# A change to a kernel

A Trainium2 kernel in Tile for eight cores. Each change is traced through the code before it is run; then its result is given, and at the end why.

## The inputs

From the reference program:

~~~python
D_MODEL = 1024
BATCH = 1
SEQ = 256
DEPTH = 2
N_A_LAYERS = max(1, DEPTH // 2)
N_B_LAYERS = DEPTH - N_A_LAYERS
D_RNN = D_MODEL
N_RG_BLOCKS = 8
RG_BW = D_RNN // N_RG_BLOCKS
CONV_WIDTH = 4
RG_C = 8.0
N_HEADS = 8
HEAD_DIM = 128
D_ATTN = N_HEADS * HEAD_DIM
MOBA_BLOCK = 256
MOBA_TOPK = 3
Q_CHUNK = 64
ROPE_THETA = 10000.0
EPS = 1e-6
NEG_INF = -1e30
kernel_name = "hawk_moba_yoco_hybrid"
_drawn_inputs = setup_float32
def setup_float32(seed: int = 0) -> dict:
    key = jax.random.key(0)
    ks = jax.random.split(key, 24)
    f32 = jnp.float32
    nA, nB = N_A_LAYERS, N_B_LAYERS
    def nrm(k, shape, scale):
        return jax.random.normal(k, shape, f32) * scale
    x = jax.random.normal(ks[0], (BATCH, SEQ, D_MODEL), f32)
    a_norm = 1.0 + nrm(ks[1], (nA, D_MODEL), 0.02)
    a_in_w = nrm(ks[2], (nA, D_MODEL, 2 * D_RNN), D_MODEL ** -0.5)
    a_conv_w = nrm(ks[3], (nA, CONV_WIDTH, D_RNN), CONV_WIDTH ** -0.5)
    a_conv_b = nrm(ks[4], (nA, D_RNN), 0.02)
    a_r_w = nrm(ks[5], (nA, N_RG_BLOCKS, RG_BW, RG_BW), RG_BW ** -0.5)
    a_r_b = nrm(ks[6], (nA, D_RNN), 0.02)
    a_i_w = nrm(ks[7], (nA, N_RG_BLOCKS, RG_BW, RG_BW), RG_BW ** -0.5)
    a_i_b = nrm(ks[8], (nA, D_RNN), 0.02)
    a_c = jax.random.uniform(ks[9], (nA, D_RNN), f32, 0.9, 0.999)
    a_base = a_c ** (1.0 / RG_C)
    a_lambda = jnp.log(a_base) - jnp.log1p(-a_base)
    a_out_w = nrm(ks[10], (nA, D_RNN, D_MODEL), D_RNN ** -0.5)
    kv_norm = 1.0 + nrm(ks[11], (D_MODEL,), 0.02)
    kv_w = nrm(ks[12], (D_MODEL, 2 * D_ATTN), D_MODEL ** -0.5)
    k_norm = 1.0 + nrm(ks[13], (HEAD_DIM,), 0.02)
    b_norm = 1.0 + nrm(ks[14], (nB, D_MODEL), 0.02)
    b_in_w = nrm(ks[15], (nB, D_MODEL, 2 * D_ATTN), D_MODEL ** -0.5)
    q_norm = 1.0 + nrm(ks[16], (nB, HEAD_DIM), 0.02)
    b_out_w = nrm(ks[17], (nB, D_ATTN, D_MODEL), D_ATTN ** -0.5)
    return {"x": x, "a_norm": a_norm, "a_in_w": a_in_w, "a_conv_w": a_conv_w, "a_conv_b": a_conv_b,
            "a_r_w": a_r_w, "a_r_b": a_r_b, "a_i_w": a_i_w, "a_i_b": a_i_b, "a_lambda": a_lambda,
            "a_out_w": a_out_w, "kv_norm": kv_norm, "kv_w": kv_w, "k_norm": k_norm,
            "b_norm": b_norm, "b_in_w": b_in_w, "q_norm": q_norm, "b_out_w": b_out_w}
def setup_float32(seed=0):
    import zlib
    import numpy as np
    out = dict(_drawn_inputs(seed))
    spreads = {}
    factors = {'a_norm': 6.02,
     'a_r_b': 8.0,
     'a_i_b': 8.0,
     'kv_norm': 8.0,
     'k_norm': 8.0,
     'b_norm': 8.0,
     'q_norm': 8.0}
    for name, (base, spread) in spreads.items():
        noise = np.random.default_rng([zlib.crc32(name.encode()), seed]).standard_normal(out[name].shape)
        drawn = base * np.exp(spread * noise) if base else spread * noise
        out[name] = __import__('jax').numpy.asarray(drawn.astype(out[name].dtype))
    for name, factor in factors.items():
        out[name] = (out[name] * factor).astype(out[name].dtype)
    return out
def setup_inputs():
    return {k: jnp.asarray(v).astype(jnp.bfloat16) for k, v in setup_float32(0).items()}
~~~

## The kernel

This version passes the check below.

~~~python
import math
import numpy as np
import concourse.bass as bass
from concourse import mybir
BF = mybir.dt.bfloat16
HF = mybir.dt.float16
F32 = mybir.dt.float32
AF = mybir.ActivationFunctionType
ALU = mybir.AluOpType
P = 128
EPS = 1e-6
NEG = -1e30
RG_C = 8.0
SYNC = mybir.DependencyInfo(mybir.DependencyClass.Sync, mybir.DependencyReason.DATA)
def input_shard_spec():
    c = ("core_a", "core_b", "hbm")
    return {
        "a_conv_w": (None, None, c),
        "a_conv_b": (None, c),
        "a_r_w": (None, c, None, None),
        "a_r_b": (None, c),
        "a_i_w": (None, c, None, None),
        "a_i_b": (None, c),
        "a_lambda": (None, c),
        "a_out_w": (None, None, c),
        "b_out_w": (None, None, c),
    }
def rope_table():
    half = 64
    inv = 10000.0 ** (-np.arange(half, dtype=np.float32) / np.float32(half))
    ang = inv[:, None].astype(np.float32) * np.arange(256, dtype=np.float32)[None, :]
    ang = np.concatenate([ang, ang], axis=0)
    return np.stack([np.cos(ang), np.sin(ang)], axis=1).astype(np.float16)
def kernel(tc, ins, outs):
    nc = tc.nc
    tab_d = nc.inline_tensor(rope_table(), name="rope_tab")
    with tc.tile_pool(name="sb", bufs=1) as sb, tc.tile_pool(
        name="ps", bufs=1, space=bass.MemoryType.PSUM
    ) as pp:
        with tc.manual_schedule():
            body(tc, nc, ins, outs[0], tab_d, sb, pp)
def body(tc, nc, ins, out, tab_d, sb, pp):
    def ps(bank, shape, dt=F32):
        return pp.tile(shape, dt, name="ps_" + bank, tag=bank)
    def st(shape, dt, name):
        return sb.tile(shape, dt, name=name)
    V, S, G, PE, SY = nc.vector, nc.scalar, nc.gpsimd, nc.tensor, nc.sync
    x = ins["x"]
    y = [st([P, P], HF, f"y{t}") for t in range(2)]
    yg = [st([P, 8, P], HF, f"yg{t}") for t in range(2)]
    x2b = [st([P, P], HF, f"x2b{t}") for t in range(2)]
    x2g = [st([P, 8, P], HF, f"x2g{t}") for t in range(2)]
    og = [st([P, m], HF, f"og{i}") for i, m in enumerate((P, 64, 64))]
    ogg = [st([P, 8, m], HF, f"ogg{i}") for i, m in enumerate((P, 64, 64))]
    ob = [st([m, P], BF, f"ob{i}") for i, m in enumerate((P, 64, 64))]
    obg = [st([m, 8, P], BF, f"obg{i}") for i, m in enumerate((P, 64, 64))]
    bufs = yg + x2g + ogg + obg
    xt = [st([P, 1024], BF, f"x{t}") for t in range(2)]
    wA = st([P, 2, 8, P], BF, "wA")
    prmA = st([8, P], BF, "prmA")
    prmT = st([4, P], BF, "prmT")
    prmL = st([1, P], BF, "prmL")
    prmB = st([3, P], BF, "prmB")
    prmC = st([18, P], BF, "prmC")
    rw = st([P, 2, P], BF, "rw")
    wAo = st([P, 8, P], BF, "wAo")
    wBo = st([P, 8, P], BF, "wBo")
    W4r = st([P, 4, 8, P], BF, "W4r")
    W4 = st([P, 4, 8, P], HF, "W4")
    tab = st([P, 2, 256], HF, "tab")
    wa_src = ins["a_in_w"][0].rearrange("(k p) n -> p k n", p=P)
    kv_src = ins["kv_w"].rearrange("(k p) n -> p k n", p=P)
    b_src = ins["b_in_w"][0].rearrange("(k p) n -> p k n", p=P)
    ident = st([P, P], BF, "ident")
    mask = st([P, P], BF, "mask")
    rot = st([P, P], BF, "rot")
    idh = st([P, P], HF, "idh")
    ones = st([P, P], BF, "ones")
    onef = st([P, 1], F32, "onef")
    epsb = st([P, 1], F32, "epsb")
    eps2 = st([P, 1], F32, "eps2")
    xbn = st([P, 4 + 256], HF, "xbn")
    wrm = st([P, 512], BF, "wrm")
    G.dma_start(prmA[:], ins["a_norm"][0].rearrange("(k p) -> k p", p=P))
    for h in range(2):
        hs_ = slice(512 * h, 512 * h + 512)
        SY.dma_start(xt[0][:, hs_], x[0, 0:P, hs_])
    SY.dma_start(xt[1][:], x[0, P : 2 * P, :])
    S.preload_act_table_set("natural_log_exp_and_others")
    acol = S.partition_id() * P
    for h in range(2):
        ks = slice(4 * h, 4 * h + 4)
        S.dma_start(wA[:, 0, ks], wa_src[:, ks, bass.ds(acol, P)])
    SY.dma_start(prmT[:], ins["a_conv_w"][0])
    col = SY.partition_id() * P
    SY.dma_start(rw[:, 0], ins["a_r_w"][0, 0])
    SY.dma_start(wA[:, 1, 0:4], wa_src[:, 0:4, bass.ds(col + 1024, P)])
    SY.dma_start(rw[:, 1], ins["a_i_w"][0, 0])
    SY.dma_start(wA[:, 1, 4:8], wa_src[:, 4:8, bass.ds(col + 1024, P)])
    SY.dma_start(W4r[:, 0], kv_src[:, :, bass.ds(col, P)])
    SY.dma_start(prmC[0:8], ins["kv_norm"].rearrange("(k p) -> k p", p=P))
    SY.dma_start(prmC[8:16], ins["b_norm"][0].rearrange("(k p) -> k p", p=P))
    SY.dma_start(prmC[16:17], ins["k_norm"][:].unsqueeze(0))
    SY.dma_start(prmC[17:18], ins["q_norm"][:, :])
    SY.dma_start(tab[:], tab_d[:, :, :])
    SY.dma_start(W4r[:, 1], b_src[:, :, bass.ds(col, P)])
    SY.dma_start(wAo[:], ins["a_out_w"][0].rearrange("(k p) n -> p k n", p=P))
    SY.dma_start(W4r[:, 2], b_src[:, :, bass.ds(col + 1024, P)])
    G.memset(ident[:], 0.0)
    G.affine_select(
        ident[:], ident[:], pattern=[[-1, P]], base=0, channel_multiplier=1,
        compare_op=ALU.not_equal, fill=1.0,
    )
    G.dma_start(prmL[:], ins["a_lambda"][:, :])
    for row, nm in enumerate(("a_conv_b", "a_r_b", "a_i_b")):
        G.dma_start(prmB[row : row + 1], ins[nm][:, :])
    G.memset(mask[:], 0.0)
    G.affine_select(
        mask[:], mask[:], pattern=[[-1, P]], base=0, channel_multiplier=1,
        compare_op=ALU.is_ge, fill=NEG,
    )
    G.memset(rot[:], 0.0)
    G.affine_select(
        rot[:], rot[:], pattern=[[-1, P]], base=-64, channel_multiplier=1,
        compare_op=ALU.not_equal, fill=-1.0,
    )
    G.affine_select(
        rot[:], rot[:], pattern=[[-1, P]], base=64, channel_multiplier=1,
        compare_op=ALU.not_equal, fill=1.0,
    )
    identf = st([P, P], F32, "identf")
    V.memset(ones[:], 1.0)
    V.memset(wrm[:], 0.0)
    V.memset(onef[:], 1.0)
    V.memset(epsb[:], EPS)
    V.memset(eps2[:], EPS * EPS)
    V.memset(xbn[:, 0:4], 0.0)
    V.tensor_copy(idh[:], ident[:])
    V.tensor_copy(identf[:], ident[:])
    wps = ps("h", [P, 512])
    def warm(n, w=512):
        for _ in range(n):
            PE.matmul(wps[:, 0:w], ones[:], wrm[:, 0:w], start=True, stop=True)
    warm(4)
    an = st([P, 8], BF, "an")
    xT = st([P, 8, 2, P], HF, "xT")
    ss = st([P, 3], F32, "ss")
    junk = st([P, 1024], BF, "junk")
    xp = [[ps("bcde"[2 * t + h], [P, 4, P], BF) for h in range(2)] for t in range(2)]
    for k in range(8):
        PE.transpose(xp[0][k // 4][:, k % 4], xt[0][:, k * P : (k + 1) * P], ident[:])
        if k == 3:
            anp = ps("a", [P, 8], BF)
            PE.transpose(anp[:], prmA[:], ident[0:8, 0:8])
    for k in range(8):
        PE.transpose(xp[1][k // 4][:, k % 4], xt[1][:, k * P : (k + 1) * P], ident[:])
    prT = ps("f", [P, 4], BF)
    PE.transpose(prT[:], prmT[:], ident[0:4, 0:4])
    def evac(t, h):
        ks = slice(4 * h, 4 * h + 4)
        V.tensor_tensor(
            xT[:, ks, t], xp[t][h][:], an[:, ks].unsqueeze(2).to_broadcast([P, 4, P]), ALU.mult
        )
    taps = st([P, 4], F32, "taps")
    rwk = st([P, 3, 4, P], HF, "rwk")
    V.tensor_copy(an[:], anp[:])
    evac(0, 0)
    evac(0, 1)
    S.activation(junk[:, 0:512], xt[0][:, 0:512], AF.Square, accum_out=ss[:, 0:1])
    S.activation(junk[:, 512:1024], xt[0][:, 512:1024], AF.Square, accum_out=ss[:, 2:3])
    S.activation(junk[:], xt[1][:], AF.Square, accum_out=ss[:, 1:2])
    evac(1, 0)
    V.tensor_copy(taps[:], prT[:])
    evac(1, 1)
    for k in range(4):
        G.tensor_scalar(rwk[:, 2, k], ident[:], taps[:, k : k + 1], None, ALU.mult)
    ssb = ps("a", [P, 2, P])
    for t, cols in ((0, (0, 2)), (1, (1,))):
        for c in cols:
            PE.matmul(
                ssb[:, t], ss[:, c : c + 1].to_broadcast([P, P]), identf[:],
                start=c == cols[0], stop=c == cols[-1],
            )
    lam_ps = ps("b", [P, 1], BF)
    PE.transpose(lam_ps[:], prmL[:], ident[0:1, 0:1])
    rbc = st([P, 2, P], F32, "rbc")
    S.activation(rbc[:], ssb[:], AF.Ln, scale=1.0 / 1024, bias=epsb[:])
    S.activation(rbc[:], rbc[:], AF.Exp, scale=-0.5)
    xb_ps = ps("g", [P, 2, P])
    for t in range(2):
        for k in range(8):
            PE.matmul(xb_ps[:, t], wA[:, 0, k], xT[:, k, t], start=k == 0, stop=k == 7)
    prB = ps("f", [P, 3], BF)
    PE.transpose(prB[:], prmB[:], ident[0:3, 0:3])
    for k in range(2):
        V.tensor_scalar(rwk[:, 0, k], rw[:, 0], taps[:, k : k + 1], None, ALU.mult)
    lam = st([P, 1], F32, "lam")
    lr = st([P, 1], F32, "lr")
    sp4 = st([P, 1], F32, "sp4")
    sm4 = st([P, 1], F32, "sm4")
    V.tensor_scalar(lr[:], lam_ps[:], -RG_C / 2, 0.0, ALU.mult, ALU.max)
    V.scalar_tensor_tensor(lam[:], lr[:], 4 / RG_C, lam_ps[:], ALU.mult, ALU.add)
    S.activation(lam[:], lam[:], AF.Exp, scale=-1.0)
    S.activation(lam[:], lam[:], AF.Ln, bias=1.0)
    S.preload_act_table_set("exp_and_others")
    V.tensor_tensor(
        xbn[:, 4:260].rearrange("p (t f) -> p t f", t=2), xb_ps[:], rbc[:], ALU.mult
    )
    for k in range(2, 4):
        V.tensor_scalar(rwk[:, 0, k], rw[:, 0], taps[:, k : k + 1], None, ALU.mult)
    prh = st([P, 1], BF, "prh")
    rib = st([P, 3], F32, "rib")
    V.tensor_copy(prh[:], prB[:, 0:1])
    V.tensor_copy(rib[:], prB[:])
    V.scalar_tensor_tensor(sp4[:], lam[:], RG_C / 2, lr[:], ALU.mult, ALU.add)
    V.tensor_scalar(sm4[:], sp4[:], -1.0, None, ALU.mult)
    g_ps = ps("d", [P, 2, P])
    ri_ps = ps("b", [P, 256])
    ii_ps = ps("c", [P, 256])
    cv_ps = ps("e", [P, 256])
    gb_ps = ps("a", [P, 2])
    for k in range(4):
        PE.matmul(g_ps[:], wA[:, 1, k], xT[:, k], start=k == 0, stop=False)
    for k in range(4):
        PE.matmul(ri_ps[:], rwk[:, 0, k], xbn[:, 1 + k : 257 + k], start=k == 0, stop=k == 3)
    for g in range(2):
        PE.matmul(gb_ps[:, g : g + 1], rw[:, g], prh[:], start=True, stop=True)
    gb = st([P, 2], F32, "gb")
    V.tensor_tensor(gb[:], gb_ps[:], rib[:, 1:3], ALU.add)
    V.tensor_scalar(gb[:], gb[:], 0.5, None, ALU.mult)
    for k in range(4):
        V.tensor_scalar(rwk[:, 1, k], rw[:, 1], taps[:, k : k + 1], None, ALU.mult)
    for k in range(4):
        PE.matmul(ii_ps[:], rwk[:, 1, k], xbn[:, 1 + k : 257 + k], start=k == 0, stop=k == 3)
    for k in range(4, 8):
        PE.matmul(g_ps[:], wA[:, 1, k], xT[:, k], start=False, stop=k == 7)
    for k in range(4):
        PE.matmul(cv_ps[:], rwk[:, 2, k], xbn[:, 1 + k : 257 + k], start=k == 0, stop=k == 3)
    prC = ps("f", [P, 18], BF)
    PE.transpose(prC[:], prmC[:], ident[0:18, 0:18])
    with tc.collective(
        replica_groups=[list(range(8))], shared_outs=[b[:] for b in bufs], sems=10
    ) as cc:
        def gather(i, dst, src):
            inc = cc.remote_dma_broadcast_einops(
                dst[:], src[:], remote_sem=cc.sems[i], repeat="R p f -> S p R f"
            )
            cc.wait_inc(cc.sems[i], inc, acquire=[dst[:]])
        gn = st([P, 2, P], F32, "gn")
        tr = st([P, 256], F32, "tr")
        a = st([P, 256], F32, "a")
        tl = st([P, 256], F32, "tl")
        w = st([P, 256], F32, "w")
        ti = st([P, 256], F32, "ti")
        tg = st([P, 2, P], F32, "tg")
        bt = st([P, 256], F32, "bt")
        hs = st([P, 256], F32, "hs")
        S.activation(tr[:], ri_ps[:], AF.Tanh, bias=gb[:, 0:1], scale=0.5)
        S.activation(a[:], tr[:], AF.Exp, bias=sm4[:], scale=sm4[:])
        S.activation(tl[:], tr[:], AF.Tanh, bias=sp4[:], scale=sp4[:])
        S.activation(ti[:], ii_ps[:], AF.Tanh, bias=gb[:, 1:2], scale=0.5)
        V.tensor_tensor(gn[:], g_ps[:], rbc[:], ALU.mult)
        S.activation(tg[:], gn[:], AF.Tanh, scale=0.5)
        S.preload_act_table_set("sqrt_and_others")
        V.tensor_tensor(w[:], a[:], a[:], ALU.mult)
        V.scalar_tensor_tensor(w[:], w[:], 1.0, tl[:], ALU.add, ALU.mult)
        for t in range(2):
            tt = slice(t * P, (t + 1) * P)
            S.activation(w[:, tt], w[:, tt], AF.Sqrt, scale=1.0 / 16)
        S.preload_act_table_set("natural_log_exp_and_others")
        V.tensor_scalar(bt[:], cv_ps[:], rib[:, 0:1], None, ALU.add)
        V.scalar_tensor_tensor(bt[:], ti[:], 1.0, bt[:], ALU.add, ALU.mult)
        V.scalar_tensor_tensor(gn[:], tg[:], 1.0, gn[:], ALU.add, ALU.mult)
        prc = st([P, 18], F32, "prc")
        V.tensor_copy(prc[:], prC[:])
        V.tensor_scalar(prc[:, 17:18], prc[:, 17:18], 1.0 / math.sqrt(P), None, ALU.mult)
        def foldv(z, k, c0):
            V.tensor_scalar(W4[:, z, k], W4r[:, z, k], prc[:, c0 + k : c0 + k + 1], None, ALU.mult)
        def foldg(z, k, c0):
            G.tensor_scalar(W4[:, z, k], W4r[:, z, k], prc[:, c0 + k : c0 + k + 1], None, ALU.mult)
        def folds(z, k, c0):
            S.activation(W4[:, z, k], W4r[:, z, k], AF.Copy, scale=prc[:, c0 + k : c0 + k + 1])
        for k in range(4):
            foldg(0, k, 0)
        warm(8)
        pcol = PE.partition_id() * P
        x2p = [ps("eg"[t], [P, P]) for t in range(2)]
        for t in range(2):
            PE.matmul(x2p[t][:], xt[t][:, bass.ds(pcol, P)], ident[:], start=True, stop=False)
        warm(8)
        for t in range(2):
            tt = slice(t * P, (t + 1) * P)
            V.tensor_tensor(bt[:, tt], bt[:, tt], w[:, tt], ALU.mult)
            V.tensor_tensor_scan(
                hs[:, tt], a[:, tt], bt[:, tt],
                0.0 if t == 0 else hs[:, t * P - 1 : t * P], ALU.mult, ALU.add,
            )
            yi = V.tensor_tensor(y[t][:], hs[:, tt], gn[:, t], ALU.mult)
            gather(t, yg[t], y[t])
        d = SY.dma_start(W4r[:, 3, 0:4], kv_src[:, 0:4, bass.ds(col + 1024, P)])
        tc.add_manual_dep(d.ins, yi.ins.name, SYNC, reason="send first")
        CG = st([P, 2, 256], F32, "CG")
        SG = st([P, 2, 256], F32, "SG")
        for z in range(2):
            for T, c in ((CG, 0), (SG, 1)):
                S.activation(T[:, z], tab[:, c], AF.Copy, scale=prc[:, 16 + z : 17 + z])
        for k in range(4, 8):
            foldv(0, k, 0)
        for k in range(8):
            foldv(1, k, 8)
        for k in range(3):
            foldg(2, k, 8)
        for k in range(3, 8):
            foldv(2, k, 8)
        for t in range(2):
            for k in range(8):
                PE.matmul(x2p[t][:], wAo[:, k], yg[t][:, k], start=False, stop=k == 7)
            if t == 0:
                warm(2)
            xi = S.copy(x2b[t][:], x2p[t][:])
            gather(2 + t, x2g[t], x2b[t])
        d = SY.dma_start(W4r[:, 3, 4:8], kv_src[:, 4:8, bass.ds(col + 1024, P)])
        tc.add_manual_dep(d.ins, xi.ins.name, SYNC, reason="send first")
        SY.dma_start(wBo[:], ins["b_out_w"][0].rearrange("(k p) n -> p k n", p=P))
        def pair(shape, dt, nm):
            return [st(shape, dt, f"{nm}{t}") for t in range(2)]
        sq = pair([P, 8, P], HF, "sq")
        usq = pair([P, 2, P], BF, "usq")
        t1 = pair([P, 2, P], HF, "t1")
        t2 = pair([P, 2, P], HF, "t2")
        mes = pair([P, P], BF, "mes")
        rr = pair([P, 2, P], F32, "rr")
        rxb = pair([P, P], F32, "rxb")
        kqn = pair([P, 2, P], HF, "kqn")
        ve = pair([P, P], HF, "ve")
        gx = pair([P, P], F32, "gx")
        ge = pair([P, P], F32, "ge")
        gs = pair([P, P], F32, "gs")
        mx = pair([P, 1], F32, "mx")
        den = pair([P, 1], F32, "den")
        rd = pair([P, 1], F32, "rd")
        rx = pair([P, 1], F32, "rx")
        pr = pair([P, 2, P], HF, "pr")
        dp = pair([P, P], HF, "dp")
        pT = pair([P, 2, P], HF, "pT")
        kq = [[None, None], [None, None]]
        ms, un, rp, gp, vp, sc, pp_, op = ([None, None] for _ in range(8))
        def mm_kq(t, z):
            kq[t][z] = ps(('ba', 'ce')[t][z], [P, P])
            for k in range(8):
                PE.matmul(kq[t][z][:], W4[:, z, k], x2g[t][:, k], start=k == 0, stop=k == 7)
        def do_sq(t):
            V.tensor_tensor(sq[t][:], x2g[t][:], x2g[t][:], ALU.mult)
        def mm_ms(t):
            ms[t] = ps('gb'[t], [P, P])
            for k in range(8):
                PE.matmul(ms[t][:], ones[:], sq[t][:, k], start=k == 0, stop=k == 7)
        def do_mes(t, E):
            if E is S:
                S.activation(mes[t][:], ms[t][:], AF.Identity, scale=EPS / 1024, bias=eps2[:])
            else:
                V.tensor_scalar(mes[t][:], ms[t][:], EPS / 1024, EPS * EPS, ALU.mult, ALU.add)
        def do_usq(t, z):
            S.activation(usq[t][:, z], kq[t][z][:], AF.Square)
        def do_t(t, z, dst, T):
            V.tensor_tensor(dst[t][:, z], kq[t][z][:], T[:, z, t * P : (t + 1) * P], ALU.mult)
        def mm_una(t):
            un[t] = ps('hg'[t], [P, 2, P])
            PE.matmul(un[t][:], ones[:], usq[t][:], start=True, stop=False)
        def mm_unb(t):
            PE.matmul(un[t][:], ones[:], mes[t][:].unsqueeze(1).to_broadcast([P, 2, P]), start=False, stop=True)
        def do_rrl(t):
            S.activation(rr[t][:], un[t][:], AF.Ln, scale=1.0 / P)
        def do_rre(t):
            S.activation(rr[t][:], rr[t][:], AF.Exp, scale=-0.5)
        def do_rxl(t):
            S.activation(rxb[t][:], ms[t][:], AF.Ln, scale=1.0 / 1024, bias=epsb[:])
        def do_rxe(t):
            S.activation(rxb[t][:], rxb[t][:], AF.Exp, scale=-0.5)
        def mm_rpa(t):
            rp[t] = ps('hh'[t], [P, 2, P])
            PE.matmul(rp[t][:], ident[:], t1[t][:], start=True, stop=False)
        def mm_rpb(t):
            PE.matmul(rp[t][:], rot[:], t2[t][:], start=False, stop=True)
        def do_kqn(t):
            V.tensor_tensor(kqn[t][:], rp[t][:], rr[t][:], ALU.mult)
        def mm_rxm(t):
            vp[t] = ps('gh'[t], [P, 2, P])
            PE.matmul(vp[t][:, 1, 0:1], rxb[t][0:1, :], onef[0:1, :], start=True, stop=True)
        def do_rxc(t):
            V.tensor_copy(rx[t][:], vp[t][:, 1, 0:1])
        def mm_g(t):
            gp[t] = ps('ea'[t], [P, P])
            for k in range(8):
                PE.matmul(gp[t][:], W4[:, 2, k], x2g[t][:, k], start=k == 0, stop=k == 7)
        def mm_v(t):
            for k in range(8):
                PE.matmul(vp[t][:, 0], x2g[t][:, k], W4[:, 3, k], start=k == 0, stop=k == 7)
        def mm_mk(t):
            sc[t] = ps('bc'[t], [P, 2, P])
            PE.matmul(sc[t][:, t], ident[:], mask[:], start=True, stop=False)
        def mm_sc(t):
            PE.matmul(sc[t][:, t], kqn[t][:, 1], kqn[t][:, 0], start=False, stop=True)
            if t:
                PE.matmul(sc[t][:, 0], kqn[t][:, 1], kqn[0][:, 0], start=True, stop=True)
        def do_mx(t):
            V.reduce_max(
                mx[t][:], sc[t][:, 0 : t + 1].rearrange("p j f -> p (j f)"),
                axis=mybir.AxisListType.X, negate=True,
            )
        def do_p(t):
            S.activation(
                pr[t][:, 0 : t + 1], sc[t][:, 0 : t + 1], AF.Exp, bias=mx[t][:], accum_out=den[t][:]
            )
        def do_rd(t):
            V.reciprocal(rd[t][:], den[t][:])
        def do_dp(t):
            V.tensor_scalar(dp[t][:], idh[:], rd[t][:], None, ALU.mult)
        def mm_pT(t):
            pp_[t] = ps('ba'[t], [P, 2, P])
            for j in range(t + 1):
                PE.matmul(pp_[t][:, j], pr[t][:, j], dp[t][:], start=True, stop=True)
        def do_pTc(t, E):
            if E is S:
                S.copy(pT[t][:, 0 : t + 1], pp_[t][:, 0 : t + 1])
            else:
                V.tensor_copy(pT[t][:, 0 : t + 1], pp_[t][:, 0 : t + 1])
        def do_gx(t):
            V.tensor_tensor(gx[t][:], gp[t][:], rxb[t][:], ALU.mult)
        def do_gc(t):
            V.tensor_scalar(ge[t][:], gx[t][:], -80.0, None, ALU.max)
        def do_ge1(t):
            S.activation(ge[t][:], ge[t][:], AF.Exp, scale=-1.0)
        def do_ge2(t):
            S.activation(ge[t][:], ge[t][:], AF.Ln, bias=1.0)
        def do_ge3(t):
            S.activation(ge[t][:], ge[t][:], AF.Exp, scale=-1.0)
        def do_gs(t):
            V.tensor_tensor(gs[t][:], gx[t][:], ge[t][:], ALU.mult)
        def do_ve(t, E):
            if E is S:
                S.activation(ve[t][:], vp[t][:, 0], AF.Copy, scale=rx[t][:])
            else:
                V.tensor_scalar(ve[t][:], vp[t][:, 0], rx[t][:], None, ALU.mult)
        def mm_pv(t):
            op[t] = ps('ah'[t], [P, P])
            for j in range(t + 1):
                PE.matmul(op[t][:], ve[j][:], pT[t][:, j], start=j == 0, stop=j == t)
        def do_og(t):
            if t == 0:
                V.tensor_tensor(og[0][:], op[0][:], gs[0][:], ALU.mult)
                gather(4, ogg[0], og[0])
                return
            for i in range(2):
                h = slice(64 * i, 64 * i + 64)
                V.tensor_tensor(og[1 + i][:], op[1][:, h], gs[1][:, h], ALU.mult)
                gather(5 + i, ogg[1 + i], og[1 + i])
        def warm2(n):
            wp2 = ps('d', [P, 512])
            for _ in range(n):
                PE.matmul(wp2[:], ones[:], wrm[:], start=True, stop=True)
        mm_kq(0, 0)
        do_sq(0)
        foldg(3, 3, 0)
        mm_kq(0, 1)
        foldg(3, 2, 0)
        foldv(3, 0, 0)
        do_usq(0, 0)
        foldv(3, 1, 0)
        do_sq(1)
        mm_ms(0)
        do_usq(0, 1)
        mm_una(0)
        do_t(0, 1, t1, CG)
        mm_kq(1, 1)
        do_mes(0, S)
        do_t(0, 0, t1, CG)
        do_t(0, 1, t2, SG)
        do_rxl(0)
        mm_unb(0)
        do_t(0, 0, t2, SG)
        mm_kq(1, 0)
        foldg(3, 6, 0)
        foldv(3, 7, 0)
        do_rrl(0)
        foldv(3, 4, 0)
        foldv(3, 5, 0)
        do_usq(1, 1)
        mm_ms(1)
        do_rre(0)
        do_t(1, 1, t1, CG)
        do_usq(1, 0)
        do_t(1, 1, t2, SG)
        mm_rpa(0)
        mm_una(1)
        do_t(1, 0, t1, CG)
        do_mes(1, S)
        mm_rpb(0)
        do_t(1, 0, t2, SG)
        do_rxe(0)
        mm_unb(1)
        do_kqn(0)
        do_rxl(1)
        mm_g(0)
        do_rrl(1)
        mm_mk(0)
        mm_sc(0)
        do_rre(1)
        mm_rpa(1)
        do_gx(0)
        mm_rpb(1)
        do_mx(0)
        do_rxe(1)
        mm_rxm(0)
        mm_mk(1)
        do_kqn(1)
        mm_g(1)
        do_p(0)
        do_gc(0)
        do_rxc(0)
        mm_sc(1)
        do_ge1(0)
        do_rd(0)
        mm_v(0)
        do_dp(0)
        do_gx(1)
        do_ge2(0)
        do_mx(1)
        mm_pT(0)
        do_ge3(0)
        mm_rxm(1)
        do_ve(0, V)
        do_pTc(0, S)
        do_gs(0)
        do_p(1)
        mm_pv(0)
        do_gc(1)
        do_rxc(1)
        do_og(0)
        do_ge1(1)
        mm_v(1)
        do_rd(1)
        do_dp(1)
        do_ge2(1)
        mm_pT(1)
        warm2(2)
        do_ge3(1)
        do_ve(1, V)
        do_pTc(1, S)
        do_gs(1)
        mm_pv(1)
        do_og(1)
        fp = [ps('feg'[i], [P, P]) for i in range(3)]
        spans = ((0, 0, P), (1, 0, 64), (1, 64, P))
        for i, (t, lo, hi) in enumerate(spans):
            PE.matmul(fp[i][0 : hi - lo], x2b[t][:, lo:hi], idh[:], start=True, stop=False)
        for i, (t, lo, hi) in enumerate(spans):
            m = hi - lo
            for k in range(8):
                PE.matmul(fp[i][0:m], ogg[i][:, k], wBo[:, k], start=False, stop=k == 7)
            oi = S.copy(ob[i][:], fp[i][0:m])
            gather(7 + i, obg[i], ob[i])
        for i, (t, lo, hi) in enumerate(spans):
            d = SY.dma_start(
                out[0, t * P + lo : t * P + hi, :], obg[i][:].rearrange("p k n -> p (k n)")
            )
            if i == 0:
                tc.add_manual_dep(d.ins, oi.ins.name, SYNC, reason="send first")
~~~

## The check

Each version is built for the chip and then run in the instruction-level simulator with its race detector on. The run must end, and the outputs must be finite and agree with the reference within bounds. A version can fail by a data race, a semaphore race, a deadlock, NaN or inf, wrong values, a read of memory that it has not written, or a refusal by the build. The simulator fills memory that was never written with NaN and refuses most reads of bytes that still belong to an earlier tile. Tile gives a tile its slot at its first write; tiles of one tag take their slots in the order in which the code first writes them, while other ready work may be reordered; a deadlock over slots is found when the kernel is built.

## Change 1, to the kernel above

~~~diff
--- before.py
+++ after.py
@@ -152,10 +152,11 @@
         if k == 3:
             anp = ps("a", [P, 8], BF)
             PE.transpose(anp[:], prmA[:], ident[0:8, 0:8])
-    for k in range(8):
-        PE.transpose(xp[1][k // 4][:, k % 4], xt[1][:, k * P : (k + 1) * P], ident[:])
-    prT = ps("f", [P, 4], BF)
-    PE.transpose(prT[:], prmT[:], ident[0:4, 0:4])
+    ssb = ps("g", [P, 2, P])
+    def bsum(t, c, start, stop):
+        PE.matmul(
+            ssb[:, t], ss[:, c : c + 1].to_broadcast([P, P]), identf[:], start=start, stop=stop
+        )
     def evac(t, h):
         ks = slice(4 * h, 4 * h + 4)
         V.tensor_tensor(
@@ -163,77 +164,88 @@
         )
     taps = st([P, 4], F32, "taps")
     rwk = st([P, 3, 4, P], HF, "rwk")
-    V.tensor_copy(an[:], anp[:])
-    evac(0, 0)
-    evac(0, 1)
-    S.activation(junk[:, 0:512], xt[0][:, 0:512], AF.Square, accum_out=ss[:, 0:1])
-    S.activation(junk[:, 512:1024], xt[0][:, 512:1024], AF.Square, accum_out=ss[:, 2:3])
-    S.activation(junk[:], xt[1][:], AF.Square, accum_out=ss[:, 1:2])
-    evac(1, 0)
-    V.tensor_copy(taps[:], prT[:])
-    evac(1, 1)
-    for k in range(4):
-        G.tensor_scalar(rwk[:, 2, k], ident[:], taps[:, k : k + 1], None, ALU.mult)
-    ssb = ps("a", [P, 2, P])
-    for t, cols in ((0, (0, 2)), (1, (1,))):
-        for c in cols:
-            PE.matmul(
-                ssb[:, t], ss[:, c : c + 1].to_broadcast([P, P]), identf[:],
-                start=c == cols[0], stop=c == cols[-1],
-            )
-    lam_ps = ps("b", [P, 1], BF)
-    PE.transpose(lam_ps[:], prmL[:], ident[0:1, 0:1])
-    rbc = st([P, 2, P], F32, "rbc")
-    S.activation(rbc[:], ssb[:], AF.Ln, scale=1.0 / 1024, bias=epsb[:])
-    S.activation(rbc[:], rbc[:], AF.Exp, scale=-0.5)
-    xb_ps = ps("g", [P, 2, P])
-    for t in range(2):
-        for k in range(8):
-            PE.matmul(xb_ps[:, t], wA[:, 0, k], xT[:, k, t], start=k == 0, stop=k == 7)
-    prB = ps("f", [P, 3], BF)
-    PE.transpose(prB[:], prmB[:], ident[0:3, 0:3])
-    for k in range(2):
-        V.tensor_scalar(rwk[:, 0, k], rw[:, 0], taps[:, k : k + 1], None, ALU.mult)
+    prh = st([P, 1], BF, "prh")
+    rib = st([P, 3], F32, "rib")
+    gb = st([P, 2], F32, "gb")
     lam = st([P, 1], F32, "lam")
     lr = st([P, 1], F32, "lr")
     sp4 = st([P, 1], F32, "sp4")
     sm4 = st([P, 1], F32, "sm4")
-    V.tensor_scalar(lr[:], lam_ps[:], -RG_C / 2, 0.0, ALU.mult, ALU.max)
-    V.scalar_tensor_tensor(lam[:], lr[:], 4 / RG_C, lam_ps[:], ALU.mult, ALU.add)
+    rbc = st([P, 2, P], F32, "rbc")
+    def fold_r(g, k, E):
+        if E is S:
+            S.activation(rwk[:, g, k], rw[:, g], AF.Copy, scale=taps[:, k : k + 1])
+        else:
+            src = ident if g == 2 else rw[:, g]
+            E.tensor_scalar(rwk[:, g, k], src[:], taps[:, k : k + 1], None, ALU.mult)
+    V.tensor_copy(an[:], anp[:])
+    evac(0, 0)
+    S.activation(junk[:, 0:512], xt[0][:, 0:512], AF.Square, accum_out=ss[:, 0:1])
+    bsum(0, 0, True, False)
+    for k in range(8):
+        PE.transpose(xp[1][k // 4][:, k % 4], xt[1][:, k * P : (k + 1) * P], ident[:])
+    prT = ps("f", [P, 4], BF)
+    PE.transpose(prT[:], prmT[:], ident[0:4, 0:4])
+    S.activation(junk[:, 512:1024], xt[0][:, 512:1024], AF.Square, accum_out=ss[:, 2:3])
+    bsum(0, 2, False, True)
+    S.activation(junk[:], xt[1][:], AF.Square, accum_out=ss[:, 1:2])
+    evac(0, 1)
+    evac(1, 0)
+    S.copy(taps[:], prT[:])
+    evac(1, 1)
+    for k in range(2):
+        fold_r(2, k, G)
+    bsum(1, 1, True, True)
+    lam_ps = ps("h", [P, 1], BF)
+    PE.transpose(lam_ps[:], prmL[:], ident[0:1, 0:1])
+    S.activation(lam[:], lam_ps[:], AF.Abs)
+    S.activation(rbc[:], ssb[:], AF.Ln, scale=1.0 / 1024, bias=epsb[:])
     S.activation(lam[:], lam[:], AF.Exp, scale=-1.0)
+    S.activation(rbc[:], rbc[:], AF.Exp, scale=-0.5)
     S.activation(lam[:], lam[:], AF.Ln, bias=1.0)
     S.preload_act_table_set("exp_and_others")
+    xb_ps = ps("a", [P, 2, P])
+    for k in range(8):
+        PE.matmul(xb_ps[:, 0], wA[:, 0, k], xT[:, k, 0], start=k == 0, stop=k == 7)
+    prB = ps("f", [P, 3], BF)
+    PE.transpose(prB[:], prmB[:], ident[0:3, 0:3])
+    for k in range(8):
+        PE.matmul(xb_ps[:, 1], wA[:, 0, k], xT[:, k, 1], start=k == 0, stop=k == 7)
+    for k in range(2):
+        fold_r(0, k, V)
+    V.tensor_copy(prh[:], prB[:, 0:1])
+    V.tensor_copy(rib[:], prB[:])
     V.tensor_tensor(
         xbn[:, 4:260].rearrange("p (t f) -> p t f", t=2), xb_ps[:], rbc[:], ALU.mult
     )
     for k in range(2, 4):
-        V.tensor_scalar(rwk[:, 0, k], rw[:, 0], taps[:, k : k + 1], None, ALU.mult)
-    prh = st([P, 1], BF, "prh")
-    rib = st([P, 3], F32, "rib")
-    V.tensor_copy(prh[:], prB[:, 0:1])
-    V.tensor_copy(rib[:], prB[:])
-    V.scalar_tensor_tensor(sp4[:], lam[:], RG_C / 2, lr[:], ALU.mult, ALU.add)
-    V.tensor_scalar(sm4[:], sp4[:], -1.0, None, ALU.mult)
+        fold_r(0, k, V)
+    for k in range(2, 4):
+        fold_r(1, k, G)
+    for k in range(2, 4):
+        fold_r(2, k, G)
     g_ps = ps("d", [P, 2, P])
     ri_ps = ps("b", [P, 256])
     ii_ps = ps("c", [P, 256])
     cv_ps = ps("e", [P, 256])
-    gb_ps = ps("a", [P, 2])
+    gb_ps = ps("g", [P, 2])
+    for g in range(2):
+        PE.matmul(gb_ps[:, g : g + 1], rw[:, g], prh[:], start=True, stop=True)
     for k in range(4):
         PE.matmul(g_ps[:], wA[:, 1, k], xT[:, k], start=k == 0, stop=False)
     for k in range(4):
         PE.matmul(ri_ps[:], rwk[:, 0, k], xbn[:, 1 + k : 257 + k], start=k == 0, stop=k == 3)
-    for g in range(2):
-        PE.matmul(gb_ps[:, g : g + 1], rw[:, g], prh[:], start=True, stop=True)
-    gb = st([P, 2], F32, "gb")
     V.tensor_tensor(gb[:], gb_ps[:], rib[:, 1:3], ALU.add)
+    V.tensor_scalar(lr[:], lam_ps[:], -RG_C / 2, 0.0, ALU.mult, ALU.max)
+    fold_r(1, 0, V)
     V.tensor_scalar(gb[:], gb[:], 0.5, None, ALU.mult)
-    for k in range(4):
-        V.tensor_scalar(rwk[:, 1, k], rw[:, 1], taps[:, k : k + 1], None, ALU.mult)
+    V.scalar_tensor_tensor(sp4[:], lam[:], RG_C / 2, lr[:], ALU.mult, ALU.add)
+    fold_r(1, 1, V)
+    V.tensor_scalar(sm4[:], sp4[:], -1.0, None, ALU.mult)
+    for k in range(4, 8):
+        PE.matmul(g_ps[:], wA[:, 1, k], xT[:, k], start=False, stop=k == 7)
     for k in range(4):
         PE.matmul(ii_ps[:], rwk[:, 1, k], xbn[:, 1 + k : 257 + k], start=k == 0, stop=k == 3)
-    for k in range(4, 8):
-        PE.matmul(g_ps[:], wA[:, 1, k], xT[:, k], start=False, stop=k == 7)
     for k in range(4):
         PE.matmul(cv_ps[:], rwk[:, 2, k], xbn[:, 1 + k : 257 + k], start=k == 0, stop=k == 3)
     prC = ps("f", [P, 18], BF)
@@ -255,32 +267,34 @@
         tg = st([P, 2, P], F32, "tg")
         bt = st([P, 256], F32, "bt")
         hs = st([P, 256], F32, "hs")
+        u = st([P, 256], F32, "u")
+        prc = st([P, 18], F32, "prc")
         S.activation(tr[:], ri_ps[:], AF.Tanh, bias=gb[:, 0:1], scale=0.5)
         S.activation(a[:], tr[:], AF.Exp, bias=sm4[:], scale=sm4[:])
-        S.activation(tl[:], tr[:], AF.Tanh, bias=sp4[:], scale=sp4[:])
+        V.tensor_scalar(u[:], tr[:], 1.0, sp4[:], ALU.add, ALU.mult)
+        S.activation(tl[:], u[:], AF.Tanh)
+        V.tensor_tensor(gn[:], g_ps[:], rbc[:], ALU.mult)
         S.activation(ti[:], ii_ps[:], AF.Tanh, bias=gb[:, 1:2], scale=0.5)
-        V.tensor_tensor(gn[:], g_ps[:], rbc[:], ALU.mult)
         S.activation(tg[:], gn[:], AF.Tanh, scale=0.5)
         S.preload_act_table_set("sqrt_and_others")
         V.tensor_tensor(w[:], a[:], a[:], ALU.mult)
+        V.tensor_scalar(bt[:], cv_ps[:], rib[:, 0:1], None, ALU.add)
         V.scalar_tensor_tensor(w[:], w[:], 1.0, tl[:], ALU.add, ALU.mult)
+        V.tensor_copy(prc[:], prC[:])
+        V.scalar_tensor_tensor(bt[:], ti[:], 1.0, bt[:], ALU.add, ALU.mult)
+        V.tensor_scalar(prc[:, 17:18], prc[:, 17:18], 1.0 / math.sqrt(P), None, ALU.mult)
+        V.scalar_tensor_tensor(gn[:], tg[:], 1.0, gn[:], ALU.add, ALU.mult)
         for t in range(2):
             tt = slice(t * P, (t + 1) * P)
             S.activation(w[:, tt], w[:, tt], AF.Sqrt, scale=1.0 / 16)
         S.preload_act_table_set("natural_log_exp_and_others")
-        V.tensor_scalar(bt[:], cv_ps[:], rib[:, 0:1], None, ALU.add)
-        V.scalar_tensor_tensor(bt[:], ti[:], 1.0, bt[:], ALU.add, ALU.mult)
-        V.scalar_tensor_tensor(gn[:], tg[:], 1.0, gn[:], ALU.add, ALU.mult)
-        prc = st([P, 18], F32, "prc")
-        V.tensor_copy(prc[:], prC[:])
-        V.tensor_scalar(prc[:, 17:18], prc[:, 17:18], 1.0 / math.sqrt(P), None, ALU.mult)
         def foldv(z, k, c0):
             V.tensor_scalar(W4[:, z, k], W4r[:, z, k], prc[:, c0 + k : c0 + k + 1], None, ALU.mult)
         def foldg(z, k, c0):
             G.tensor_scalar(W4[:, z, k], W4r[:, z, k], prc[:, c0 + k : c0 + k + 1], None, ALU.mult)
         def folds(z, k, c0):
             S.activation(W4[:, z, k], W4r[:, z, k], AF.Copy, scale=prc[:, c0 + k : c0 + k + 1])
-        for k in range(4):
+        for k in range(8):
             foldg(0, k, 0)
         warm(8)
         pcol = PE.partition_id() * P
@@ -304,8 +318,6 @@
         for z in range(2):
             for T, c in ((CG, 0), (SG, 1)):
                 S.activation(T[:, z], tab[:, c], AF.Copy, scale=prc[:, 16 + z : 17 + z])
-        for k in range(4, 8):
-            foldv(0, k, 0)
         for k in range(8):
             foldv(1, k, 8)
         for k in range(3):
~~~

### Trace

1. Hunks in order.
 - Hunk 1 moves the `xt[1]` transposes and `prT` later, defines `ssb = ps("g", [P, 2, P])` (was tag `a`) and adds helper `bsum`.
 - Hunk 2, first half: `prh`, `rib`, `gb`, `lam` and others are declared earlier. `fold_r` is added. The Square calls interleave with `bsum`. `taps` is copied by ScalarE.
 - Hunk 2, middle: `lam_ps` moves from tag `b` to tag `h`. AF.Abs replaces the VectorE form. `xb_ps` goes to `a` (was `g`), and `prB` sits between its two halves.
 - Hunk 2, end: `gb_ps` goes to `g` (was `a`). The `rwk` folds are split over VectorE and GpSimd, and the `g_ps` and `ii_ps` order changes.
 - Hunk 3: new `u`, `prc` earlier, `tl` from `u`, VectorE lines reordered, and `foldg(0, k, 0)` for eight k.
 - Hunk 4: the `foldv(0, k, 0)` loop for k 4..7 is removed.

2. `ssb` on tag `g`. Is anything else in `g` earlier? The first writer of `g` is `bsum(0, 0, True, False)`. The only later tiles are `gb_ps`, `x2p[1]`, `ms[0]`, `un[1]`, `vp[0]`, `fp[2]`. The last reader of `ssb` is `S.activation(rbc[:], ssb[:], AF.Ln, ...)`, before `gb_ps` is written. This closes.

3. Accumulation flags in `ssb`. t=0: column 0 with start, then column 2 with stop. Between them PE writes `xp[1]` in tags `d`, `e` and `prT` in `f`, which are other banks, so no clear touches the open group. Then `bsum(1, 1, True, True)` starts and clears the bits of the bank. The Trainium skill's PSUM page says `first_mm` clears bits and not data, and group t=0 is already closed. The sums stand.

4. Could `bsum(0, 0)` block PE in a circle? It needs `ss[:, 0:1]` from the Square over `xt[0][:, 0:512]`, which needs only the DMA of x, and `identf` from `V.tensor_copy(identf[:], ident[:])`, placed earlier on VectorE. `evac(0, 0)` needs the tile-0 transposes and `an`, already issued. No circle here.

5. Tags `a`, `b`, `c`, `d`, `e`, `f`. `a`: `anp`, read by `V.tensor_copy(an...)`, then `xb_ps`, read by the `xbn` product, then `kq[0][1]`. `b`: `xp[0][0]`, then `ri_ps`. `c`: `xp[0][1]`, then `ii_ps`. `d`: `xp[1][0]`, then `g_ps`. `e`: `xp[1][1]`, then `cv_ps`. `f`: `prT`, read by `S.copy(taps[:], prT[:])`, then `prB`, then `prC`. `prB`'s write on PE waits on the taps copy; ScalarE reaches that after three Squares that depend on no later PE work. These close.

6. Tag `h`. What lives there? `wps = ps("h", [P, 512])` is made before, and its first write is `warm(4)`. The pool has `bufs=1`, so tag `h` has one slot. The changed code makes `lam_ps = ps("h", [P, 1], BF)` and first writes it with `PE.transpose(lam_ps[:], prmL[:], ident[0:1, 0:1])`. Is `wps` finished by then?

7. Accesses of `wps`, in code order: `warm(4)` near the start, then, after the collective opens, `warm(8)` following the `foldg(0, k, 0)` loop, another `warm(8)` after the `x2p` start matmuls, and `warm(2)` in the `x2p` loop for t == 0. Each runs `PE.matmul(wps[:, 0:w], ones[:], wrm[:, 0:w], start=True, stop=True)` on the same object; `warm` closes over `wps`, and no line rebinds it. The diff leaves all of these in place. The four calls make 4 + 8 + 8 + 2 = 22 matmuls, of which 18 come after the `lam_ps` transpose.

8. What does the slot need? A tile's release depends on all its accessors, so `wps` is released only after the last of the 22 matmuls, in `warm(2)`. `lam_ps` needs that slot at its first write, so the transpose waits on the release. The transpose and the remaining 18 matmuls are all on PE, and the body is under `tc.manual_schedule()`, so PE takes them in code order: transpose first.

9. Might the later matmuls run ahead of the transpose? Even with ready work reordered, `warm(2)` sits in the loop after `PE.matmul(x2p[t][:], wAo[:, k], yg[t][:, k], ...)`. But the plain warm matmuls depend only on `ones` and `wrm`, so data alone would not forbid moving all 18 up. PE's order under the manual schedule is the written one; the Trainium skill's tensor engine page allows only LDWEIGHTS to be pulled ahead, with MATMULs in program order. So the transpose waits on matmuls queued behind it: a circle over the one slot of `h`.

10. How did the earlier version avoid this? It put `lam_ps` in `b`, and the next user of `h` was `un[0] = ps('hg'[0], ...)`, written in `mm_una(0)` after `warm(2)`. Only after every `wps` matmul did another tile ask for `h`. The second warming helper has its own tile, `wp2 = ps('d', [P, 512])`, so it does not extend `wps`.

11. Remaining places. `fold_r`: GpSimd reads `ident`, `rw` and `taps`, all SBUF, so no PSUM access by GpSimd. `rwk[:, 0]` k 0..3 by VectorE; `rwk[:, 1]` k 2, 3 by GpSimd and 0, 1 by VectorE; `rwk[:, 2]` k 0..1 then 2..3 by GpSimd. All twelve are written before their matmuls.

12. Arithmetic. `lam` = |x|, then exp(-|x|), then ln(1 + that); `lr` = max(-4x, 0). `sp4 = 4*lam + lr` equals 4·softplus(-x), as before. `lam_ps` is read again at `lr`, after `lam`'s Abs read, so its use extends to there. `u = (tr + 1)*sp4` matches the former bias and scale form.

13. `prc` is written from `prC` before the folds that use it; the eight `foldg(0, k, 0)` cover W4 slot 0 in full, so removing the `foldv` loop leaves no unwritten slice. `u` adds 1 KiB per partition.

14. Weighing. The only fault met is the slot circle on `h`: `lam_ps` waits on the release of `wps`, and that release waits on `warm(8)`, `warm(8)` and `warm(2)` behind it on PE. It holds on every run under the written order, and a deadlock over slots is found when the kernel is built. No race or wrong value is reached first. The forecast is a deadlock found at the build.

Verdict before the run: it deadlocks (chance of passing: 4 in 100).

### Result

The version deadlocked.

~~~text
concourse.bass_interp.DeadlockException: Deadlock detected!
Tile ps_h_257 (needed by I-258, InstMatmult from kernel.py::200) is waiting for a slot of tag 'h' of pool 'ps' (bufs=1); all of that tag's slots are held by ps_h_199.
If the tiles on a line above must be live at the same time, raise bufs= for their tag or give some of them another tag.
Core 0, ins I-259, InstActivation from kernel.py::201 deadlocked waiting for instruction I-258, InstMatmult from kernel.py::200 to complete in instruction I-259
Core 0, ins I-260, InstActivation from kernel.py::202 deadlocked waiting for instruction I-259, InstActivation from kernel.py::201 to start in instruction I-260
Core 0, ins I-261, InstActivation from kernel.py::203 deadlocked waiting for instruction I-259, InstActivation from kernel.py::201 to complete in instruction I-261
Core 0, ins I-261, InstActivation from kernel.py::203 deadlocked waiting for instruction I-260, InstActivation from kernel.py::202 to start in instruction I-261
Core 0, ins I-262, InstActivation from kernel.py::204 deadlocked waiting for instruction I-260, InstActivation from kernel.py::202 to complete in instruction I-262
Core 0, ins I-262, InstActivation from kernel.py::204 deadlocked waiting for instruction I-261, InstActivation from kernel.py::203 to start in instruction I-262
Core 0, ins I-263, InstActivation from kernel.py::205 deadlocked waiting for instruction I-261, InstActivation from kernel.py::203 to complete in instruction I-263
Core 0, ins I-263, InstActivation from kernel.py::205 deadlocked waiting for instruction I-262, InstActivation from kernel.py::204 to start in instruction I-263
Core 0, ins I-264, InstLoadActFuncSet from kernel.py::206 deadlocked waiting for instruction I-263, InstActivation from kernel.py::205 to start in instruction I-264
Core 0, ins I-266, InstMatmult from kernel.py::209 deadlocked waiting for instruction I-
~~~

## Trying a fix

Steps 6 to 9 found it: `ps_h_257` is `lam_ps`, first written by I-258, and `ps_h_199` is `wps`, still owed 18 matmuls behind it. A repair needs a slot already free; tag `c` is, after `evac(0, 1)`, and `ii_ps` takes it only after `lr`.

~~~diff
--- before.py
+++ after.py
@@ -197,5 +197,5 @@
         fold_r(2, k, G)
     bsum(1, 1, True, True)
-    lam_ps = ps("h", [P, 1], BF)
+    lam_ps = ps("c", [P, 1], BF)
     PE.transpose(lam_ps[:], prmL[:], ident[0:1, 0:1])
     S.activation(lam[:], lam_ps[:], AF.Abs)
~~~

Tag `h` again serves only `wps` until `un[0]`. On `c` the order becomes `xp[0][1]`, `lam_ps`, `ii_ps`: the transpose waits for `evac(0, 1)`, which needs only earlier PE work, and `ii_ps` waits for `lr`, which VectorE runs before the `fold_r(1, 0, V)` that `ii_ps` needs anyway. No bank is added. The remaining risk is a fault in the reordered section that the deadlock hid; the traced arithmetic and flags show none, so a pass is likely. Chance of passing: 90 in 100.

The patched version passed the check.

The run confirms that moving `lam_ps` to tag `c` removes the deadlock and exposes no other fault in the check; the patched version was not run on a chip. The patch cures the fault and keeps the change's other lines. It gives up a little freedom: the `lam_ps` transpose now waits for `evac(0, 1)`. Tag `b` would close as well, with `ri_ps` then waiting for `lr`. A slot already free is not the only repair: by the same reading `lam_ps` could stay in `h` if the `warm` calls behind it wrote a new tile, so that `wps` ended with `warm(4)`. Neither of these was run.

## Why change 1 failed

Tile frees a slot only after all accessors of the tile that holds it. With `bufs=1`, a newcomer's first write waits for every access of the holder, so none of those accesses may wait for that write in turn, through data or through an engine's order. On one in-order engine this means that the holder's accesses must all be issued ahead of the newcomer's first write. The rule comes from Tile's slot behaviour and the message.

On a chip. The build stops while the instructions are being ordered, so no program exists and nothing reaches a chip.

The trace in hindsight. The forecast was right. Steps 7 and 8 decided it, and both hold: they count the `wps` matmuls and set the transpose in front of most of them.

The list of six later tiles of tag `g` in step 2 is complete. Step 5 stops each tag's list short of its last tiles.

Step 9 leans on the written order for PE, and the deadlock bears that out. Step 4 asked whether `bsum(0, 0)` closes a circle and found none; the patched version keeps those lines and passes.

To carry over. When a change puts a tile on a tag whose slots are all held, as one holder does with `bufs=1`, list every access of the holder, including those made through a helper such as `warm`. Check that none of them waits for the newcomer's first write, whether through data or because it is queued behind that write on an in-order engine.
